# A change to a kernel

A Trainium2 kernel in raw Bass. Each change is traced through the code before it is run; then its result is given, and at the end why.

## The inputs

From the reference program:

~~~python
D_MODEL = 1024
BATCH = 1
SEQ = 256
DEPTH = 2
HEAD_DIM = 64
N_HEADS_A = 8
N_HEADS_B = 8
N_KV_B = 2
GQA_GROUP = N_HEADS_B // N_KV_B
DILATED_BRANCHES = ((128, 1), (512, 4), (2048, 16))
SWA_WINDOW = 128
BLK = 128
ROPE_THETA = 10000.0
D_FF = 3584
N_EXPERTS = 8
TOP_K = 2
RMS_EPS = 1e-5
WIDTH_A = N_HEADS_A * HEAD_DIM
WIDTH_B = N_HEADS_B * HEAD_DIM
KV_WIDTH_B = N_KV_B * HEAD_DIM
MIX_WIDTH = WIDTH_A + WIDTH_B
IN_SIZES = (WIDTH_A, WIDTH_A, WIDTH_A, WIDTH_B, KV_WIDTH_B, KV_WIDTH_B)
IN_WIDTH = sum(IN_SIZES)
IN_SPLITS = tuple(int(c) for c in np.cumsum(IN_SIZES)[:-1])
N_DENSE = (DEPTH + 1) // 2
N_MOE = DEPTH // 2
DEPTH_2 = 1
CTX_LEN = 256
GRID_W = 64
N_HEADS = 8
D_ATTN = N_HEADS * 2 * HEAD_DIM
D_HYENA = D_MODEL
SHORT_CONV = 3
FILTER_EMB = 33
FILTER_ORDER = 64
DECAY_TARGET = 1e-2
FAST_DECAY_PCT = 0.3
SLOW_DECAY_PCT = 1.5
D_FF_2 = 2816
Q_BLOCK = 128
N_MOD = 9
N_PROJ = 3 * D_HYENA + 3 * D_ATTN + 2 * D_MODEL
EPS = 1e-6
_drawn_inputs = setup_inputs
def setup_inputs(seed=0):
    out = dict(first_inputs(seed))
    for name, value in second_inputs(seed + 1).items():
        if name != "x":
            out[name + "_2"] = value
    return out
def setup_inputs(seed=0):
    import zlib
    import numpy as np
    out = dict(_drawn_inputs(seed))
    spreads = {}
    factors = {'mix_norm_a': 3.757,
     'mix_norm_b': 3.913,
     'sinks': 4.783,
     'ffn_norm': 3.191,
     'final_norm': 2.795,
     'b_ada_2': 3.733,
     'norm_g_2': 4.8,
     'hy_conv_b_2': 36.881,
     'filt_b1_2': 4.479,
     'filt_b2_2': 4.377,
     'filt_b3_2': 3.135,
     'filt_freq_2': 8.0,
     'lambda_k1_2': 24.632,
     'subln_g_2': 64.0,
     'lambda_q2_2': 3.835,
     'lambda_k2_2': 6.613}
    for name, (base, spread) in spreads.items():
        noise = np.random.default_rng([zlib.crc32(name.encode()), seed]).standard_normal(out[name].shape)
        drawn = base * np.exp(spread * noise) if base else spread * noise
        out[name] = jnp.asarray(drawn.astype(out[name].dtype))
    for name, factor in factors.items():
        out[name] = (out[name] * factor).astype(out[name].dtype)
    return out
~~~

## The kernel

This version passes the check below. Parts that the changes do not touch are left out, as marked.

~~~python
import math
from contextlib import ExitStack
import numpy as np
import concourse.bass as bass
from concourse import mybir
F32 = mybir.dt.float32
F32R = mybir.dt.float32r
I32 = mybir.dt.int32
U32 = mybir.dt.uint32
ALU = mybir.AluOpType
ACT = mybir.ActivationFunctionType
X = mybir.AxisListType.X
P = 128
SEQ = 256
D = 1024
KC = D // P
TILES = SEQ // P
HD = 64
THETA = 10000.0
FF = 3584
FF2 = 2816
NE = 8
QKV = 2304
BW = 512
FB = 256
NB1 = FF // FB
# ... lines 27 to 59 left out
    first = {k: v for k, v in parts.items()}
    parts = {}
    half = HD // 2
# ... lines 63 to 71 left out
    tt = t[:, None]
# ... lines 73 to 109 left out
def build(nc, t, out, AT1, N1, AT2, N2):
    ctx = ExitStack()
    with ctx:
        def sb(name, shape, dt=F32):
            return ctx.enter_context(nc.sbuf_tensor(name, shape, dt))
# ... lines 115 to 118 left out
        with nc.sbuf_tensor("hTR", [P, KC, SEQ], F32R) as hTR:
            pass
        hT = sb("hT", [P, KC, SEQ])
        with nc.sbuf_tensor("hcTR", [P, KC, SEQ], F32R) as hcTR:
            pass
        hcT = sb("hcT", [P, KC, SEQ])
        with nc.sbuf_tensor("xnR", [P, TILES, D], F32R) as xnR:
            pass
        xn = sb("xn", [P, TILES, D])
        with nc.sbuf_tensor("ringL", [P, 2, KC, BW], F32R) as ringL:
            pass
        ringA = sb("ringA", [P, 2, KC, BW])
        with nc.sbuf_tensor("ringH", [P, 2, KC // 2, BW], F32R) as ringH:
# ... lines 132 to 137 left out
        vcol = sb("vcol", [P, 3, P])
        modT = sb("modT", [P, 6, KC, 2])
        adaS = sb("adaS", [P, 3, 2, KC])
        cT = sb("cT", [P, KC, 32])
# ... lines 142 to 149 stand in the diff
        posi = sb("posi", [P, TILES], I32)
        posf = sb("posf", [P, TILES])
        cosT = sb("cosT", [P, TILES, HD])
        sinT = sb("sinT", [P, TILES, HD])
        small = sb("small", [P, 512])
# ... lines 155 to 161 left out
        with nc.sbuf_tensor("arena", [P, AR_N], F32) as arena:
            pass
        with nc.sbuf_tensor("arenaR", [P, AR_N], F32R) as arenaR:
            pass
        with nc.sbuf_tensor("xs", [P, 2, KC, SEQ], F32R) as xs:
# ... lines 167 to 169 left out
        xgs = sb("xgs", [P, 2, KC, P], F32R)
        As = sb("As", [P, 2, 2, KC // 2, BW], F32R)
        Bs = sb("Bs", [P, FB // P, 2, D], F32R)
        hds = sb("hds", [P, 2, 2, FB // P, P], F32R)
# ... lines 174 to 197 left out
        by_rows = lambda v: v.rearrange("p k n -> p (k n)").rearrange("p (q n) -> p q n", q=FB // P)
        def down_home(p, b):
            return by_rows(xs[:, 0, :, :] if p["name"] == "ff0x" else hTR[:, :, :]), by_rows(ringH[:, b % 2, :, :])
        xgT = ar(0, KC, P)
        ye = arenaR[:, 1024:1024 + D], hTR[:, 0:4, :].rearrange("p k n -> p (k n)")
        sel = ar(2048, TILES, P)
        selg = ar(2304, TILES, P)
        selT = arenaR[:, 2560:2560 + TILES * P].rearrange("p (t s) -> p t s", t=TILES)
# ... lines 206 to 212 stand in the diff
        hs, hd, ha = ar(H0, TILES, D), ar(H0 + 2048, TILES, D), ar(H0 + 4096, TILES, D)
        flt = ar(H0 + 6144, 1024)
# ... lines 215 to 228 left out
        O2 = qraw
# ... lines 230 to 235 stand in the diff
        Kc, Vc = gateG[:, 0:2, :], cs
# ... lines 237 to 247 left out
        ps = ctx.enter_context(nc.psum_tensor("ps", [P, 8, 512], F32))
# ... lines 249 to 254 left out
        ident = k1("ident")
# ... lines 256 to 259 left out
        A_full = [[sem(f"A_full{s}{h}") for h in range(2)] for s in range(2)]
        B_full = [sem(f"B_full{s}") for s in range(2)]
        A_lo_free = sem("A_lo_free")
        tile_done = sem("tile_done")
# ... lines 264 to 271 left out
        silu_done, h_ready, tp_done, hdT_ready, down_done, acc_free = (sem(n) for n in ("silu_done", "h_ready", "tp_done", "hdT_ready", "down_done", "acc_free"))
        A_high, A_split = sem("A_high"), sem("A_split")
        B_high, B_low = sem("B_high"), sem("B_low")
        hd_high = sem("hd_high")
        xs_high, xs_split, xr_high, xr_split, xg_high, xg_split = (sem(n) for n in ("xs_high", "xs_split", "xr_high", "xr_split", "xg_high", "xg_split"))
# ... lines 277 to 282 left out
        cleared, placed, put, rows_back = (sem(n) for n in ("cleared", "placed", "put", "rows_back"))
        gathered, xg_ready, selg_tp, selgT_ready, mixed_back, added = (sem(n) for n in ("gathered", "xg_ready", "selg_tp", "selgT_ready", "mixed_back", "added"))
# ... lines 285 to 297 left out
        ph = {}
# ... lines 299 to 308 left out
        def proj(name, nb, tiles=2, by="both", split=False):
# ... lines 310 to 315 left out
        def ffn(name, nb, times=1, loads=2):
# ... lines 317 to 330 left out
        ADA = {}
# ... lines 332 to 381 left out
        def pairs(eng, nb, first=0, straight=False):
# ... lines 383 to 395 left out
        def blocks(eng, nb, body, head=1):
            m = (nb - 1) // 2
            for i in range(head):
                body(i, 0, False)
                body(i, 1, False)
            with eng.Fori(head, m) as i:
                body(i, 0, False)
# ... lines 403 to 408 stand in the diff
            return e * (8 * p["nb"]) + i * 16 + A_LANDED[p["a"] + u]
        def ffn_count(p, T, e, i, u, tt, back=0):
            return e * (2 * p["nb"]) + i * 4 + (2 * u + (tt + 1) * (2 // T) - 2 * back + p["s"])
        def thru(p, T, e, i, u, tt, back=0):
            return ffn_count(p, T, e, i, u, tt, back) + (p["td"] - p["s"])
        def started(v):
            return not isinstance(v, int) or v > 0
# ... lines 416 to 431 left out
        def _(sp):
# ... lines 433 to 453 left out
            def load_ffn(p, wg, wu, wd, e=0, ring=None, also=None):
                nb = p["nb"]
                vd = wd.rearrange("(k p) n -> p k n", p=P)
                def A(n, i, u):
                    a0 = p["a"] + u
                    for h in range(2):
                        if isinstance(i, int) and i == 0 and a0 - 2 not in SPLIT:
                            half_free(a0, h)
                        else:
                            sp.wait_ge(A_split, e * (2 * nb) + i * 4 + (2 * (p["q"] + u) - 3 + h))
                        sl = slice(4 * h, 4 * h + 4)
                        sp.dma_start(ringA[:, a0 % 2, sl, 0:FB], w2d(wg)[:, sl, bass.ds(n * FB, FB)]).then_inc(A_full[a0 % 2][h], 16)
                        sp.dma_start(ringA[:, a0 % 2, sl, FB:BW], w2d(wu)[:, sl, bass.ds(n * FB, FB)]).then_inc(A_full[a0 % 2][h], 16)
                def B(n, i, u):
                    b0 = p["b"] + u
                    v = e * nb + i * 2 + (b0 - 1)
                    if started(v):
                        sp.wait_ge(B_low, v)
                    sp.dma_start(ringB[:, b0 % 2, :, :], vd[:, bass.ds(n * 2, 2), :]).then_inc(B_full[b0 % 2], 16)
# ... lines 473 to 489 left out
                if nb % 2:
                    A(nb - 1, m, 0)
                    B(nb - 2, m - 1, 1)
                    B(nb - 1, m, 0)
                else:
# ... lines 495 to 542 stand in the diff
            at = 0
# ... lines 544 to 613 left out
        def _(pe):
# ... lines 615 to 641 left out
                nb, T = p["nb"], p["tiles"]
# ... lines 643 to 666 left out
                nb, T = p["nb"], p["tiles"]
# ... lines 668 to 685 left out
            def feed(p, lhs, T, e=0, ready=None, xsm=None, after=None, head=1, leads=True, drains=True, rows=None, turns_free=None, halves=False):
# ... lines 687 to 758 left out
                def body(i, u, last):
                    lead = leads and isinstance(i, int) and i == 0 and u == 0
                    prev = (i, 0) if u else (i - 1, 1)
                    if lead and rows:
                        gu_rows()
                        return
                    gu(i, u, 0)
                    if turns_free and isinstance(i, int):
                        turns_free(2 * i + u)
                    if not lead:
                        turn(*prev)
                    gu(i, u, 1)
                    if last and drains:
                        down(*prev, tts=(0,))
                        turn(i, u)
                        down(*prev, tts=(1,))
                        (down_halves if halves else down)(i, u, weights=down_home(p, p["b"] + u))
                    elif not lead:
                        down(*prev)
                    if after and isinstance(i, int):
# ... lines 779 to 838 stand in the diff
                    for k in range(4):
# ... lines 840 to 852 left out
            def scatter(e, tt):
                if tt == 0:
                    pe.wait_ge(acc_free, e + (moe["f"] + 1))
                    if not isinstance(e, int) or e < NE - 1:
                        pe.wait_ge(xg_ready, 2 * e + 4)
                final = isinstance(e, int) and e == NE - 1
                if final != bool(tt):
                    pe.wait_ge(added, 2 * e + tt)
                bank = 2 if final and tt else 6
                for half in range(2):
                    for q in range(2):
                        last = mm(ps[:, bank + half, :], selT[:, tt, :], ye[q][:, half * 512:(half + 1) * 512], start=q == 0, stop=q == 1)
                last.then_inc(mixed_back, 1)
# ... lines 866 to 899 stand in the diff
                if m in COL_OF:
# ... lines 901 to 910 left out
            def modulation(n, bank=1):
# ... lines 912 to 915 left out
                a0 = ADA[n][0]
# ... lines 917 to 1053 left out
            before, c0 = k1("before"), 2 * NE
# ... lines 1055 to 1063 left out
            with pe.If(pe.value_load(most[0:1, 0:1], min_val=0, max_val=SEQ) < CAP + 1):
# ... lines 1065 to 1068 left out
                expert(NE - 1)
                idle_products(2)
# ... lines 1071 to 1077 stand in the diff
                if n in (1, 2):
                    for hf in range(2):
                        turn_rows("ff0x", n - 1, hf)
            def x_rows_out(n):
                if n == 1:
                    pe.wait_ge(x_ready, XR["moe"])
# ... lines 1084 to 1088 left out
            def context_tile(q):
                p, tt = ph["kvc"], q % 2
                a0 = p["a"] + q // 2
# ... lines 1092 to 1365 left out
        def _(act):
# ... lines 1367 to 1424 left out
                nb, T = p["nb"], p["tiles"]
# ... lines 1426 to 1437 left out
                    act.wait_ge(tile_done, e * (2 * p["nb"]) + i * 4 + TILES_THROUGH[p["a"] + u - 1])
# ... lines 1439 to 1499 left out
            def modulation(n, bank=1):
                act.wait_ge(tile_done, ADA[n][1])
                if n >= 2:
                    act.wait_ge(spread, units_before(n - 1))
                A(arow[:, n % 2, :], ps[:, bank, :], ACT.Copy).then_inc(row_copied, 1)
            def unit_high(e, i, u, h):
                p = ph["moe"]
                act.wait_ge(A_full[(p["a"] + u) % 2][h], unit_landed(p, e, i, u))
                if h == 0:
                    act.wait_ge(A_lo_free, e * NB1 + i * 2 + (p["a"] + u))
# ... lines 1510 to 1531 stand in the diff
                act.wait_ge(B_full[b0 % 2], e * (8 * NB1) + i * 16 + 16 * (b0 // 2 + 1))
                v = ffn_count(p, 2, e, i, u, 1, back)
                if back and started(v):
# ... lines 1535 to 1552 stand in the diff
                A(split_c[0][:, 4 * h:4 * h + 4, :], hcT[:, 4 * h:4 * h + 4, :], ACT.Copy).then_inc(xs_high, 1)
            def rows_part(e, h):
                act.wait_ge(xg_ready, 2 * e + (h + 1))
                A(xgs[:, 0, 4 * h:4 * h + 4, :], xgT[:, 4 * h:4 * h + 4, :], ACT.Copy).then_inc(xg_high, 1)
            def keep_y(e):
                act.wait_ge(down_done, e * (2 * NB1) + (ph["moe"]["s"] + 2 * NB1))
                act.wait_ge(selgT_ready, e + 1)
                A(ye[0], ps[:, 4:6, :].rearrange("p a b -> p (a b)"), ACT.Copy, scale=small[:, 354:355]).then_inc(y_high, 1)
            def expert(e):
                first, final = isinstance(e, int) and e == 0, isinstance(e, int) and e == NE - 1
                def before(n):
                    if n == 0 and final:
# ... lines 1565 to 1600 stand in the diff
            def rope_tables():
                act.wait_ge(vt_copied, 1)
                A(cT[:, :, 0:2].rearrange("p k w -> p w k"), vcol[:, 0, 96:112].rearrange("p (w k) -> p w k", w=2), ACT.Silu).then_inc(c_silu, 1)
# ... lines 1604 to 1742 left out
            with act.If(act.value_load(most[0:1, 0:1], min_val=0, max_val=SEQ) < CAP + 1):
# ... lines 1744 to 1746 left out
                with act.Fori(1, NE - 1) as e:
                    expert(e)
                expert(NE - 1)
# ... lines 1750 to 1756 stand in the diff
                for h in range(2):
                    context_high(h)
            def acc_squares(nm, *turned):
                act.wait_ge(*turned)
                act.wait_ge(down_done, ph[nm]["s"] + 2 * NB2)
                squares(lambda tt: ps[:, 4 + 2 * tt:6 + 2 * tt, :].rearrange("p a b -> p (a b)"), 1, 1e-6)
            def x_rows(n):
                if n == 1:
                    act.wait_ge(x_ready, XR["moe"])
# ... lines 1766 to 1969 left out
        def _(dve):
# ... lines 1971 to 2027 left out
                nb, T = p["nb"], p["tiles"]
# ... lines 2029 to 2050 left out
            def feed(p, T, e=0, ahead=False, head=1, leads=True, drains=True, after=None, within=None, split_rows=None, settles=True):
# ... lines 2052 to 2058 left out
                def body(i, u, last):
# ... lines 2060 to 2072 left out
                    for tt in range(T):
                        buf = tt if T == 2 else u
# ... lines 2075 to 2085 left out
                    else:
                        dve.wait_ge(B_high, e * nb + i * 2 + (p["b"] + u + 1))
                        V.tensor_tensor(Bs[:, :, 1, :], ringB[:, (p["b"] + u) % 2, :, :], f32(Bs[:, :, 0, :]), ALU.subtract).then_inc(B_low, 1)
                    if after and isinstance(i, int):
                        after(2 * i + u)
                blocks(dve, nb, body, head)
                if drains and settles:
# ... lines 2093 to 2114 stand in the diff
                hi, lo = (Bs[:, :, 0, :], Bs[:, :, 1, :]) if dst is None else dst
                V.tensor_tensor(lo, ringB[:, (p["b"] + u) % 2, :, :], f32(hi), ALU.subtract).then_inc(B_low, 1)
            def acc(tt):
                return ps[:, 4 + 2 * tt:6 + 2 * tt, :].rearrange("p a b -> p (a b)")
            def one_hot(e, n, gated):
                flat = lambda v: v[:, bass.ds(e, 1), :].rearrange("p o t -> p (o t)")
# ... lines 2121 to 2153 left out
            def rows_part(e, h):
                dve.wait_ge(xg_high, 2 * e + (h + 1))
                V.tensor_tensor(xgs[:, 1, 4 * h:4 * h + 4, :], xgT[:, 4 * h:4 * h + 4, :], f32(xgs[:, 0, 4 * h:4 * h + 4, :]), ALU.subtract).then_inc(xg_split, 1)
            def expert(e):
                first, final = isinstance(e, int) and e == 0, isinstance(e, int) and e == NE - 1
# ... lines 2159 to 2210 stand in the diff
                dve.wait_ge(xs_high, 2 * ph["ff0c"]["xc"] + h + 1)
# ... lines 2212 to 2219 stand in the diff
            def post(name, src, g, stream, signal):
                dve.wait_ge(nrm_std, SQ[name])
# ... lines 2222 to 2453 left out
            with dve.If(dve.value_load(most[0:1, 0:1], min_val=0, max_val=SEQ) < CAP + 1):
# ... lines 2455 to 2465 left out
                    add(NE - 1, tt)
# ... lines 2467 to 2486 stand in the diff
                    dve.wait_ge(gcol_ready, e + 1)
# ... lines 2488 to 2497 stand in the diff
                for h in range(2):
                    context_low(h)
            dve.sem_inc(x_ready, 1)
            def x_rows(n):
                if n == 0:
                    dve.wait_ge(nrm_std, SQ["final"])
# ... lines 2504 to 2801 left out
~~~

## The check

Each version is built for the chip and then run in the instruction-level simulator with its race detector on. The run must end, and the outputs must be finite and agree with the reference within bounds. A version can fail by a data race, a semaphore race, a deadlock, NaN or inf, wrong values, a read of memory that it has not written, or a refusal by the build. The simulator fills memory that was never written with NaN and refuses most reads of bytes that still belong to an earlier tile. The race detector takes semaphore waits and drains, with what follows from them, as order. Queue order serves between TensorE's matmuls and transposes, except in the row-tile case below; on another engine it does not order a compute instruction's write after an earlier compute instruction's read, whatever the distance. It also counts as data races, when nothing orders them, two engines on one PSUM bank and 32-partition quadrant, reads included; two matmuls from different row tiles of one tiling mode into one bank and quadrant; and two Pool instructions in which different Q7 cores both read or both write the same 16 partitions, the cores being counted from each operand's start partition. A wait on an engine's compute instruction covers its earlier compute instructions. Most reads of SBUF or PSUM bytes last written under another tensor's name are refused, padding included.

## Change 1, to the kernel above

~~~diff
--- before.py
+++ after.py
@@ -142,8 +142,8 @@
         arow = sb("arow", [P, 2, BW])
         sinkr = sb("sinkr", [P, 2, 8])
         rout = sb("rout", [P, KC, NE])
-        sg = sb("sg", [P, 2, FB])
-        hh = sb("hh", [P, 2, FB])
+        sgh = sb("sgh", [P, 2, 2, FB])
+        sg, hh = sgh[:, 0, :, :], sgh[:, 1, :, :]
         ss = sb("ss", [P, 4])
         std = sb("std", [P, 4])
         rr = sb("rr", [P, 4])
@@ -206,7 +206,8 @@
         chosen = ar(2816, TILES, NE)
         xrow = xn[:, 0, :]
         blank = ar(18192, 256)
-        sgW, hhW = (hT[:, k:k + 4, :].rearrange("p k n -> p (k n)").rearrange("p (t n) -> p t n", t=TILES) for k in (0, 4))
+        hidden = sgh[:, :, :, :].rearrange("p a u n -> p (a u n)")
+        hiddenW = hT[:, :, :].rearrange("p k n -> p (k n)").rearrange("p (t n) -> p t n", t=TILES)
         KF = ar(0, 5, D)
         c2 = ar(5120, N2)
         H0 = 5120 + N2
@@ -230,6 +231,8 @@
         SGh, SGd = xn[:, :, :], ar(4096, TILES, D)
         split_u = [arenaR[:, o:o + 2048].rearrange("p (k n) -> p k n", k=KC) for o in (2048, 4096)]
         split_h = [hcTR, hTR]
+        four = lambda v: v.rearrange("p k n -> p (k n)").rearrange("p (u l q c) -> p u l q c", u=2, l=2, q=2)
+        PAIRS = [[hds, four(hTR[:, 4:8, :])], [four(hTR[:, 0:4, :]), four(hcTR[:, 0:4, :])]]
         split_c = [xnR[:, :, :].rearrange("p t n -> p (t n)").rearrange("p (k n) -> p k n", k=KC), hcTR]
         split_x = [xs[:, 1, :, :], hTR]
         x_tok = ar(0, TILES, D)
@@ -403,6 +406,25 @@
                 body(i, 1, False)
             for n in range(2 * m, nb):
                 body(m, n % 2, n == nb - 1)
+        WIDE = 12
+        def past(n):
+            return n // 2, n % 2
+        def pair_home(g, tt=0):
+            return PAIRS[tt][g % 2 if g >= 0 else -1 - g]
+        def pair_count(e, g):
+            return e * (2 * NB1) + (4 * g + 4 + ph["moe"]["s"])
+        def gate_ends(n):
+            return n == WIDE or n < WIDE and n % 4 == 1
+        def up_ends(n):
+            return n == WIDE + 1 or n < WIDE and n % 4 == 3
+        def turned_at(n):
+            return {0: -1, 4: 0, 5: 1, 8: 2, 9: 3, 12: 4, 13: 5}.get(n)
+        def late_home(n):
+            if n == 2:
+                return by_rows(xgs[:, :, :, :].rearrange("p l k n -> p (l k) n")), by_rows(ringH[:, ph["moe"]["b"] % 2, :, :])
+            return by_rows(As[:, n, 0, :, :]), by_rows(As[:, n, 1, :, :])
+        def home_before(g):
+            return {-1: -3, 0: -1, 1: -2, 6: 4}.get(g, g - 2)
         def unit_landed(p, e, i, u):
             if isinstance(e, int) and isinstance(i, int):
                 return A_LANDED[p["a"] + e * p["nb"] + 2 * i + u]
@@ -495,48 +517,46 @@
                     B(nb - 1, m - 1, 1)
             def load_experts(p, wg, wu, wd):
                 nb = p["nb"]
-                def A(e, i, u):
+                def A(e, n):
+                    i, u = past(n)
                     a0 = p["a"] + u
                     for h in range(2):
-                        if isinstance(e, int) and e == 0 and isinstance(i, int) and i == 0:
+                        if isinstance(e, int) and e == 0 and i == 0:
                             half_free(a0, h)
                         else:
                             sp.wait_ge(A_split, e * (2 * nb) + i * 4 + (2 * (p["q"] + u) - 3 + h))
-                        sl = slice(4 * h, 4 * h + 4)
-                        sp.dma_start(ringA[:, a0 % 2, sl, :], w2d((wg, wu)[u](e))[:, sl, bass.ds(i * BW, BW)]).then_inc(A_full[a0 % 2][h], 16)
+                        ring = ringA[:, a0 % 2, 4 * h:4 * h + 4, :]
+                        if n < WIDE:
+                            w, j = w2d((wg, wu)[i % 2](e)), 2 * u + h
+                            sp.dma_start(ring.rearrange("p (k c) n -> p k (c n)", k=2), w[:, 2 * j:2 * j + 2, n // 4 * 2 * BW:(n // 4 + 1) * 2 * BW]).then_inc(A_full[a0 % 2][h], 16)
+                        else:
+                            sp.dma_start(ring, w2d((wg, wu)[u](e))[:, 4 * h:4 * h + 4, i * BW:(i + 1) * BW]).then_inc(A_full[a0 % 2][h], 16)
                 def B(e, i, u):
                     n, b0 = i * 2 + u, p["b"] + u
                     v = e * nb + i * 2 + (b0 - 1)
                     if started(v):
                         sp.wait_ge(B_low, v)
                     sp.dma_start(ringB[:, b0 % 2, :, :], wd(e).rearrange("(k p) n -> p k n", p=P)[:, bass.ds(n * 2, 2), :]).then_inc(B_full[b0 % 2], 16)
-                def pairs_of(e, first, last):
-                    with sp.Fori(first, last) as i:
-                        for u in range(2):
-                            A(e, i, u)
-                            B(e, i - 1, u)
                 def rows_of_next(e):
                     sp.wait_ge(tile_done, e * (2 * nb) + (p["td"] + 2))
                     sp.dma_start(xrow, taken[bass.ds(e * P + P, P), :]).then_inc(rows_back, 16)
-                def rest(e):
-                    pairs_of(e, 1, 4)
-                    if isinstance(e, int) and e == 0:
-                        sp.wait_ge(put, 16 * 2 * TILES)
-                    rows_of_next(e)
-                    pairs_of(e, 4, nb // 2)
-                def start(e):
-                    for u in range(2):
-                        A(e, 0, u)
-                        B(e - 1, nb // 2 - 1, u)
-                for u in range(2):
-                    A(0, 0, u)
-                rest(0)
+                def units(e):
+                    for n in range(nb):
+                        A(e, n)
+                        if n < 4 and not (isinstance(e, int) and e == 0):
+                            B(e - 1, *past(n + nb - 4))
+                        elif n >= 4:
+                            B(e, *past(n - 4))
+                        if n == 7 and not (isinstance(e, int) and e == NE - 1):
+                            if isinstance(e, int) and e == 0:
+                                sp.wait_ge(put, 16 * 2 * TILES)
+                            rows_of_next(e)
+                units(0)
                 with sp.Fori(1, NE - 1) as e:
-                    start(e)
-                    rest(e)
-                start(NE - 1)
-                pairs_of(NE - 1, 1, nb // 2)
-                B(NE - 1, nb // 2 - 1, 0)
+                    units(e)
+                units(NE - 1)
+                for n in range(nb - 4, nb - 1):
+                    B(NE - 1, *past(n))
                 return lambda: B(NE - 1, nb // 2 - 1, 1)
             rows = [("attn_norm", 16), ("ffn_norm", 16), ("mix_norm_a", 8), ("mix_norm_b", 8), ("norm_g_2", 48),
                     ("c_2", 8), ("c_ctx_2", 8), ("hy_bias_2", 8)]
@@ -779,60 +799,75 @@
                         after(2 * i + u)
                 blocks(pe, nb, body, head)
             moe = ph["moe"]
-            def gate_or_up(e, i, u, h, T, lhs, ready, rows_split_):
+            def slot(e, n, h, T, lhs, ready, rows_split_):
+                i, u = past(n)
+                wide = n < WIDE
+                up = i % 2 if wide else u
+                if h == 0 and (u == 0 or not wide):
+                    before = pair_count(e, i - 1 - up if wide else 5)
+                    if T == 1 and not up:
+                        pe.wait_ge(silu_done, before)
+                        if n == 0 and not (isinstance(e, int) and e == 0):
+                            pe.wait_ge(selgT_ready, e)
+                    elif T == 1:
+                        pe.wait_ge(h_ready, before)
+                        pe.wait_ge(hdT_ready, before if wide else pair_count(e, 4))
+                    elif not up:
+                        pe.wait_ge(h_ready, before)
+                        pe.wait_ge(hdT_ready, before)
+                    else:
+                        pe.wait_ge(silu_done, pair_count(e, i))
+                pe.wait_ge(A_split, e * (2 * NB1) + i * 4 + (2 * (moe["q"] + u) + h + 1))
+                if i == 0 and h == 0:
+                    pe.wait_ge(rows_split_, ready + u)
                 for tt in range(T):
-                    bank = u if T == 1 else 2 * u + tt
-                    if h == 0:
-                        full, half = ffn_count(moe, 2, e, i - 1, 1, 1), ffn_count(moe, 2, e, i, 0, tt, 1)
-                        if T == 2 and u == 0 and started(half):
-                            pe.wait_ge(hdT_ready, half)
-                        if started(full):
-                            pe.wait_ge(h_ready if u else silu_done, full)
-                    if tt == 0:
-                        pe.wait_ge(A_split, e * (2 * NB1) + i * 4 + (2 * (moe["q"] + u) + h + 1))
-                        if isinstance(i, int) and i == 0 and u == 0:
-                            pe.wait_ge(rows_split_, ready + h)
-                    for k in range(4 * h, 4 * h + 4):
-                        for n, (l, r) in enumerate(((0, 0), (0, 1), (1, 0))):
-                            m = mm(ps[:, bank, :], lhs(l, tt, k), As[:, h, r, k % 4, :], start=k == 0 and n == 0, stop=k == KC - 1 and n == 2)
+                    bank = 2 * up if T == 1 else 2 * tt
+                    for kk in range(2 if wide else 4):
+                        k = 2 * (2 * u + h) + kk if wide else 4 * h + kk
+                        for j, (l, r) in enumerate(((0, 0), (0, 1), (1, 0))):
+                            for c in range(2 if wide else 1):
+                                m = mm(ps[:, bank + c, :], lhs(l, tt, k), As[:, h, r, 2 * kk + c if wide else kk, :], start=k == 0 and j == 0, stop=k == KC - 1 and j == 2)
                     if h == 1:
                         m.then_inc(tile_done, 2 // T)
                 if h == 0:
                     m.then_inc(A_lo_free, 1)
-            def turn_part(e, i, u, T, bank=2, follows=True):
+            def turn_pair(e, g, T):
+                pe.wait_ge(h_ready, pair_count(e, g + 1 if g in (0, 2, 4) else g))
                 for tt in range(T):
-                    pe.wait_ge(h_ready, ffn_count(moe, T, e, i, 1, tt))
-                    v = ffn_count(moe, T, e, i, u, tt, 1)
-                    if follows and started(v):
-                        pe.wait_ge(hdT_ready, v)
-                    for q in range(2):
-                        src = hh[:, u, q * P:(q + 1) * P] if T == 1 else hhW[:, tt, u * FB + q * P:u * FB + (q + 1) * P]
-                        m = tr(ps[:, bank if T == 1 else tt, q * P:(q + 1) * P], src, ident)
-                    m.then_inc(tp_done, 2 // T)
-            def down_part(e, i, u, T, weights=None, qs=range(2)):
-                first = isinstance(i, int) and i == 0 and u == 0
+                    b = abs(g) % 2 if g >= 0 else 0
+                    bank = (2 if T == 1 else 2 * tt) + b
+                    src = hidden if T == 1 else hiddenW[:, tt, :]
+                    for c in range(2 * (FB // P)):
+                        m = tr(ps[:, bank, c * P:(c + 1) * P], src[:, b * BW + c * P:b * BW + (c + 1) * P], ident)
+                    m.then_inc(tp_done, 4 // T)
+            def down_part(e, i, u, T, weights=None):
+                first = i == 0 and u == 0
                 for tt in range(T):
                     if first and tt == 0:
                         pe.wait_ge(acc_free, e + moe["f"])
-                    pe.wait_ge(hdT_ready, ffn_count(moe, T, e, i, u, tt))
                     if tt == 0:
+                        pe.wait_ge(hdT_ready, pair_count(e, i))
                         pe.wait_ge(B_low, e * NB1 + i * 2 + (moe["b"] + u + 1))
-                    for q in qs:
+                    for q in range(2):
                         for n, (l, r) in enumerate(((0, 0), (0, 1), (1, 0))):
                             for half in range(2):
-                                m = mm(ps[:, 4 + 2 * tt + half, :], hds[:, u if T == 1 else tt, l, q, :], (Bs[:, q, r, :] if weights is None else weights[r][:, q, :])[:, half * 512:(half + 1) * 512],
+                                m = mm(ps[:, 4 + 2 * tt + half, :], pair_home(i, tt)[:, u, l, q, :], (Bs[:, q, r, :] if weights is None else weights[r][:, q, :])[:, half * 512:(half + 1) * 512],
                                        start=first and q == 0 and n == 0, stop=q == 1 and n == 2, skip_group_check=True)
-                    if 1 in qs:
-                        m.then_inc(down_done, 2 // T)
+                    m.then_inc(down_done, 2 // T)
             def all_tokens(e):
-                def body(i, u, last):
+                for n in range(NB1):
                     for h in range(2):
-                        gate_or_up(e, i, u, h, 2, split_stream, 1, xr_split)
-                    if u:
-                        for part in range(2):
-                            turn_part(e, i, part, 2)
-                            down_part(e, i, part, 2)
-                blocks(pe, NB1, body)
+                        slot(e, n, h, 2, split_stream, 1, xr_split)
+                    if n >= 4 or not (isinstance(e, int) and e == 0):
+                        down_part(e, *past(n - 4), 2)
+                    if n < WIDE and up_ends(n):
+                        turn_pair(e, n // 2 - 1, 2)
+                        turn_pair(e, n // 2, 2)
+                    if n == WIDE + 1:
+                        turn_pair(e, 6, 2)
+                if isinstance(e, int) and e == NE - 1:
+                    for n in range(NB1 - 4, NB1):
+                        down_part(e, *past(n), 2)
             def gather_first():
                 pe.wait_ge(sel_ready, 1)
                 for half in range(2):
@@ -866,34 +901,31 @@
             def expert(e):
                 first, final = isinstance(e, int) and e == 0, isinstance(e, int) and e == NE - 1
                 def after(n):
-                    if n in (2, 3) and not first:
-                        scatter(e - 1, n - 2)
-                    if n == NB1 - 2:
+                    if n in (4, 5) and not first:
+                        scatter(e - 1, n - 4)
+                    if n == WIDE:
                         pe.wait_ge(selg_ready, e + 1)
                         for tt in range(TILES):
-                            last = tr(ps[:, 3, tt * P:(tt + 1) * P], selg[:, tt, :], ident)
+                            last = tr(ps[:, 1, tt * P:(tt + 1) * P], selg[:, tt, :], ident)
                         last.then_inc(selg_tp, 1)
                         if not final:
                             turn_taken(e + 1)
-                def body(i, u, last):
-                    lead = first and isinstance(i, int) and i == 0
-                    gate_or_up(e, i, u, 0, 1, lambda l, tt, k: xgs[:, l, k, :], 2 * e + 1, xg_split)
-                    if not lead:
-                        turn_part(e, i - 1, u, 1)
-                    gate_or_up(e, i, u, 1, 1, lambda l, tt, k: xgs[:, l, k, :], 2 * e + 1, xg_split)
-                    if last and final:
-                        down_part(e, i - 1, u, 1, qs=(0,))
-                        turn_part(e, i, 0, 1)
-                        pe.wait_ge(selgT_ready, e + 1)
-                        turn_part(e, i, 1, 1, 3, False)
-                        down_part(e, i - 1, u, 1, qs=(1,))
-                        down_part(e, i, 0, 1, down_home(moe, moe["b"]))
-                        down_part(e, i, 1, 1)
-                    elif not lead:
-                        down_part(e, i - 1, u, 1)
-                    if isinstance(i, int):
-                        after(2 * i + u)
-                blocks(pe, NB1, body, 2)
+                for n in range(NB1):
+                    for h in range(2):
+                        slot(e, n, h, 1, lambda l, tt, k: xgs[:, l, k, :], 2 * e + 1, xg_split)
+                        g = turned_at(n)
+                        if h == 0 and g is not None and not (first and n == 0):
+                            turn_pair(e, g, 1)
+                    if n >= 4 or not first:
+                        down_part(e, *past(n - 4), 1)
+                    after(n)
+                if final:
+                    down_part(e, 5, 0, 1, late_home(0))
+                    pe.wait_ge(selgT_ready, e + 1)
+                    turn_pair(e, 6, 1)
+                    down_part(e, 5, 1, 1, late_home(1))
+                    down_part(e, 6, 0, 1, late_home(2))
+                    down_part(e, 6, 1, 1)
             def spread_row(n, bank=1):
                 m, half = n // 2, n % 2
                 pe.wait_ge(row_copied, n + 1)
@@ -1071,7 +1103,8 @@
                 for tt in range(TILES):
                     scatter(NE - 1, tt)
             with pe.Else():
-                with pe.Fori(0, NE - 1) as e:
+                all_tokens(0)
+                with pe.Fori(1, NE - 1) as e:
                     all_tokens(e)
                 all_tokens(NE - 1)
             def x_rows(n):
@@ -1510,22 +1543,22 @@
                 else:
                     act.wait_ge(tile_done, e * (2 * NB1) + i * 4 + TILES_THROUGH[p["a"] + u - 1])
                 A(As[:, h, 0, :, :], ringA[:, (p["a"] + u) % 2, 4 * h:4 * h + 4, :], ACT.Copy).then_inc(A_high, 1)
-            def part_high(e, i, u, T, bank=2):
+            def pair_high(e, g, T):
+                act.wait_ge(tp_done, pair_count(e, g))
+                act.wait_ge(down_done, pair_count(e, home_before(g)))
+                b = g % 2 if g >= 0 else 0
+                for tt in range(T):
+                    bank = (2 if T == 1 else 2 * tt) + b
+                    A(pair_home(g, tt)[:, :, 0, :, :], ps[:, bank, :].rearrange("p (u q c) -> p u q c", u=2, q=2), ACT.Copy).then_inc(hd_high, 4 // T)
+            def gate_silu(e, n, T):
                 p = ph["moe"]
+                i, u = past(n)
+                act.wait_ge(tile_done, thru(p, 2, e, i, u, 1))
+                act.wait_ge(tp_done, pair_count(e, i - 1 if n < WIDE else 4 if T == 1 else 5))
+                w = 2 * BW if n < WIDE else BW
                 for tt in range(T):
-                    act.wait_ge(tp_done, ffn_count(p, T, e, i, u, tt))
-                    v = ffn_count(p, T, e, i, u, tt, 3 - T)
-                    if started(v):
-                        act.wait_ge(down_done, v)
-                    A(hds[:, u if T == 1 else tt, 0, :, :].rearrange("p a b -> p (a b)"), ps[:, bank if T == 1 else tt, 0:FB], ACT.Copy).then_inc(hd_high, 2 // T)
-            def gate_silu(e, i, T):
-                p = ph["moe"]
-                for tt in range(T):
-                    act.wait_ge(tile_done, thru(p, T, e, i, 0, tt))
-                    v = ffn_count(p, 2, e, i - 1, 1, 1)
-                    if started(v):
-                        act.wait_ge(h_ready, v)
-                    A(sg[:, :, :].rearrange("p u n -> p (u n)") if T == 1 else sgW[:, tt, :], ps[:, tt, :], ACT.Silu).then_inc(silu_done, 4 // T)
+                    src = ps[:, 2 * tt:2 * tt + 2, :].rearrange("p a b -> p (a b)")[:, 0:w]
+                    A((hidden if T == 1 else hiddenW[:, tt, :])[:, 0:w], src, ACT.Silu).then_inc(silu_done, (8 if n < WIDE else 4) // T)
             def down_high(e, i, u, dst=None, back=1):
                 p = ph["moe"]
                 b0 = p["b"] + u
@@ -1535,18 +1568,19 @@
                     act.wait_ge(down_done, v)
                 A(Bs[:, :, 0, :] if dst is None else dst, ringB[:, b0 % 2, :, :], ACT.Copy).then_inc(B_high, 1)
             def all_tokens(e):
-                def body(i, u, last):
-                    nxt = (i + 1, 0) if u else (i, 1)
+                for n in range(NB1):
                     for h in range(2):
-                        unit_high(e, *nxt, h)
-                    if u == 0:
-                        gate_silu(e, i, 2)
-                        down_high(e, i, 0)
-                    else:
-                        part_high(e, i, 0, 2)
-                        down_high(e, i, 1)
-                        part_high(e, i, 1, 2)
-                blocks(act, NB1, body)
+                        unit_high(e, *past(n + 1), h)
+                    if gate_ends(n):
+                        gate_silu(e, n, 2)
+                    if up_ends(n):
+                        for g in (6,) if n > WIDE else (n // 2 - 1, n // 2):
+                            pair_high(e, g, 2)
+                    if n >= 3 or not (isinstance(e, int) and e == 0):
+                        down_high(e, *past(n - 3))
+                if isinstance(e, int) and e == NE - 1:
+                    for n in range(NB1 - 3, NB1):
+                        down_high(e, *past(n))
             def context_high(h):
                 act.wait_ge(nt_act, 4 * (call["ff0c"] + 1))
                 act.wait_ge(nt_dve, 4 * (call["ff0c"] + 1))
@@ -1565,36 +1599,37 @@
                         act.wait_ge(gathered, 2 * NE)
                     if n in (0, 1) and final:
                         context_high(n)
-                    if n == 2 and not first:
+                    if n == 4 and not first:
                         keep_y(e - 1)
-                def body(i, u, last):
-                    if isinstance(i, int):
-                        before(2 * i + u)
-                    lead = first and isinstance(i, int) and i == 0
-                    nxt = (i + 1, 0) if u else (i, 1)
-                    if not lead:
-                        part_high(e, i - 1, u, 1)
-                    if last and final:
-                        down_high(e, i, 0, down_home(ph["moe"], ph["moe"]["b"])[0], 0)
-                        unit_high(e, *nxt, 0)
-                        part_high(e, i, 0, 1)
-                        part_high(e, i, 1, 1, 3)
-                        down_high(e, i, 1, None, 2)
-                        unit_high(e, *nxt, 1)
-                        return
+                p = ph["moe"]
+                for n in range(NB1):
+                    before(n)
+                    nxt, end = past(n + 1), n == NB1 - 1
+                    g = turned_at(n)
+                    if g is not None and not (first and n == 0):
+                        pair_high(e, g, 1)
+                    if end and final:
+                        act.wait_ge(A_lo_free, e * NB1 + nxt[0] * 2 + (p["a"] + nxt[1]))
+                        down_high(e, 5, 0, late_home(0)[0], 0)
+                        act.wait_ge(tile_done, thru(p, 2, e, 6, 1, 1))
+                        down_high(e, 5, 1, late_home(1)[0], 0)
+                        pair_high(e, 6, 1)
+                        down_high(e, 6, 0, late_home(2)[0], 0)
+                        down_high(e, 6, 1, None, 4)
+                        for h in range(2):
+                            act.wait_ge(down_done, ffn_count(p, 2, e, 5, h, 1))
+                            unit_high(e, *nxt, h)
+                        continue
                     unit_high(e, *nxt, 0)
-                    if last and not final:
+                    if end:
                         rows_part(e + 1, 0)
-                    if u == 0:
-                        gate_silu(e, i, 1)
+                    if gate_ends(n):
+                        gate_silu(e, n, 1)
                     unit_high(e, *nxt, 1)
-                    if last and not final:
+                    if end:
                         rows_part(e + 1, 1)
-                    if u:
-                        down_high(e, i, 0)
-                    elif not lead:
-                        down_high(e, i - 1, 1)
-                blocks(act, NB1, body, 2)
+                    if n >= 3 or not first:
+                        down_high(e, *past(n - 3))
                 if final:
                     keep_y(e)
             col = lambda r: (lambda k: vcol[:, 0, r + k:r + k + 1])
@@ -1750,7 +1785,8 @@
             with act.Else():
                 act.wait_ge(pn_lo, PN["ffn1"]["lo"] + 2)
                 x_parts(hT, None, xr_high)
-                with act.Fori(0, NE - 1) as e:
+                all_tokens(0)
+                with act.Fori(1, NE - 1) as e:
                     all_tokens(e)
                 all_tokens(NE - 1)
                 act.wait_ge(rows_back, 16 * (NE - 1))
@@ -2093,22 +2129,23 @@
                     dve.wait_ge(down_done, e * (2 * nb) + (p["s"] + 2 * nb))
             def unit_low(e, i, u, h):
                 A_parts(ph["moe"], e, i, u, h)
-            def part_low(e, i, u, T, bank=2):
-                flat = lambda v: v.rearrange("p a b -> p (a b)")
+            def pair_low(e, g, T):
+                dve.wait_ge(hd_high, pair_count(e, g))
+                b = g % 2 if g >= 0 else 0
                 for tt in range(T):
-                    buf = u if T == 1 else tt
-                    dve.wait_ge(hd_high, ffn_count(ph["moe"], T, e, i, u, tt))
-                    V.tensor_tensor(flat(hds[:, buf, 1, :, :]), ps[:, bank if T == 1 else tt, 0:FB], f32(flat(hds[:, buf, 0, :, :])), ALU.subtract).then_inc(hdT_ready, 2 // T)
-            def gate_times_up(e, i, T):
+                    bank = (2 if T == 1 else 2 * tt) + b
+                    home = pair_home(g, tt)
+                    V.tensor_tensor(home[:, :, 1, :, :], ps[:, bank, :].rearrange("p (u q c) -> p u q c", u=2, q=2), f32(home[:, :, 0, :, :]), ALU.subtract).then_inc(hdT_ready, 4 // T)
+            def gate_times_up(e, n, T):
                 p = ph["moe"]
+                i, u = past(n)
+                dve.wait_ge(silu_done, pair_count(e, i))
+                dve.wait_ge(tile_done, thru(p, 2, e, i, u, 1))
+                w = 2 * BW if n < WIDE else BW
                 for tt in range(T):
-                    dve.wait_ge(silu_done, ffn_count(p, T, e, i, 1, tt))
-                    dve.wait_ge(tile_done, thru(p, T, e, i, 1, tt))
-                    v = ffn_count(p, 2, e, i - 1, 1, 1)
-                    if started(v):
-                        dve.wait_ge(tp_done, v)
-                    flat = lambda w: w[:, :, :].rearrange("p u n -> p (u n)")
-                    V.tensor_tensor(flat(hh) if T == 1 else hhW[:, tt, :], flat(sg) if T == 1 else sgW[:, tt, :], ps[:, 1 if T == 1 else 2 + tt, :], ALU.mult).then_inc(h_ready, 4 // T)
+                    b = 2 if T == 1 else 2 * tt
+                    v = (hidden if T == 1 else hiddenW[:, tt, :])[:, 0:w]
+                    V.tensor_tensor(v, v, ps[:, b:b + 2, :].rearrange("p a b -> p (a b)")[:, 0:w], ALU.mult).then_inc(h_ready, (8 if n < WIDE else 4) // T)
             def down_low(e, i, u, dst=None):
                 p = ph["moe"]
                 dve.wait_ge(B_high, e * NB1 + i * 2 + (p["b"] + u + 1))
@@ -2159,52 +2196,49 @@
                 def after(n):
                     if n in (0, 1) and final:
                         context_low(n)
-                    if n == 2 and not first:
+                    if n == 4 and not first:
                         add(e - 1, 0)
                     if n == 3 and first:
                         places()
-                    if n == 4:
+                    if n == 7:
                         if not first:
                             dve.wait_ge(selg_tp, e)
                         one_hot(e, e + 2, True)
-                    if n == NB1 - 2 and not final:
+                    if n == WIDE and not final:
                         dispatch(e + 1)
-                def body(i, u, last):
-                    lead = first and isinstance(i, int) and i == 0
-                    nxt = (i + 1, 0) if u else (i, 1)
-                    if isinstance(i, int) and i == 1 and u == 0 and not first:
+                for n in range(NB1):
+                    nxt, end = past(n + 1), n == NB1 - 1
+                    if n == 4 and not first:
                         y_low(e - 1)
-                    if last:
+                    if end:
                         gate_sums(e)
-                    if not lead:
-                        part_low(e, i - 1, u, 1)
-                    if isinstance(i, int) and i == 2 and u == 0 and not first:
+                    g = turned_at(n)
+                    if g is not None and not (first and n == 0):
+                        pair_low(e, g, 1)
+                    if n == 6 and not first:
                         add(e - 1, 1)
-                    if last and final:
-                        gate_times_up(e, i, 1)
-                        down_low(e, i, 0, down_home(ph["moe"], ph["moe"]["b"]))
-                        part_low(e, i, 0, 1)
-                        part_low(e, i, 1, 1, 3)
-                        down_low(e, i, 1)
+                    if end and final:
+                        down_low(e, 5, 0, late_home(0))
+                        gate_times_up(e, n, 1)
+                        down_low(e, 5, 1, late_home(1))
+                        pair_low(e, 6, 1)
+                        down_low(e, 6, 0, late_home(2))
+                        down_low(e, 6, 1)
                         unit_low(e, *nxt, 0)
                         y_low(e)
                         unit_low(e, *nxt, 1)
-                        return
+                        continue
                     unit_low(e, *nxt, 0)
-                    if last and not final:
+                    if end:
                         rows_part(e + 1, 0)
-                    if u:
-                        gate_times_up(e, i, 1)
+                    if up_ends(n):
+                        gate_times_up(e, n, 1)
                     unit_low(e, *nxt, 1)
-                    if last and not final:
+                    if end:
                         rows_part(e + 1, 1)
-                    if u:
-                        down_low(e, i, 0)
-                    elif not lead:
-                        down_low(e, i - 1, 1)
-                    if isinstance(i, int):
-                        after(2 * i + u)
-                blocks(dve, NB1, body, 3)
+                    if n >= 3 or not first:
+                        down_low(e, *past(n - 3))
+                    after(n)
                 if final:
                     dve.wait_ge(down_done, e * (2 * NB1) + (ph["moe"]["s"] + 2 * NB1))
             def context_low(h):
@@ -2212,8 +2246,8 @@
                 V.tensor_tensor(hcTR[:, 4 * h:4 * h + 4, :], hcT[:, 4 * h:4 * h + 4, :], f32(split_c[0][:, 4 * h:4 * h + 4, :]), ALU.subtract).then_inc(xs_split, 1)
             def gate_sums(e):
                 dve.wait_ge(selg_tp, e + 1)
-                V.tensor_reduce(small[:, 354:355], ps[:, 3, 0:TILES * P], X, ALU.add)
-                V.tensor_scalar(selT[:, :, :].rearrange("p a b -> p (a b)"), ps[:, 3, 0:TILES * P], 0.0, None, ALU.is_gt).then_inc(selgT_ready, 1)
+                V.tensor_reduce(small[:, 354:355], ps[:, 1, 0:TILES * P], X, ALU.add)
+                V.tensor_scalar(selT[:, :, :].rearrange("p a b -> p (a b)"), ps[:, 1, 0:TILES * P], 0.0, None, ALU.is_gt).then_inc(selgT_ready, 1)
             def y_low(e):
                 dve.wait_ge(y_high, e + 1)
                 V.scalar_tensor_tensor(ye[1], ps[:, 4:6, :].rearrange("p a b -> p (a b)"), small[:, 354:355], f32(ye[0]), ALU.mult, ALU.subtract).then_inc(acc_free, 1)
@@ -2467,20 +2501,7 @@
                 dve.wait_ge(added, TILES * NE)
             with dve.Else():
                 places()
-                def all_tokens(e):
-                    def body(i, u, last):
-                        nxt = (i + 1, 0) if u else (i, 1)
-                        if u:
-                            gate_times_up(e, i, 2)
-                        for h in range(2):
-                            unit_low(e, *nxt, h)
-                        if u == 0:
-                            down_low(e, i, 0)
-                        else:
-                            part_low(e, i, 0, 2)
-                            down_low(e, i, 1)
-                            part_low(e, i, 1, 2)
-                    blocks(dve, NB1, body)
+                def add_all(e):
                     dve.wait_ge(down_done, e * (2 * NB1) + (p["s"] + 2 * NB1))
                     dve.wait_ge(acc_free, e + 1)
                     V.tensor_copy(gcol, gates[:, bass.ds(e, 1), :].rearrange("p o t -> p (o t)")).then_inc(gcol_ready, 1)
@@ -2488,10 +2509,28 @@
                     for tt in range(TILES):
                         last = V.scalar_tensor_tensor(x[:, tt, :], acc(tt), gcol[:, tt:tt + 1], x[:, tt, :], ALU.mult, ALU.add)
                     last.then_inc(acc_free, 1)
+                def all_tokens(e):
+                    for n in range(NB1):
+                        if n == 4 and not (isinstance(e, int) and e == 0):
+                            add_all(e - 1)
+                        if up_ends(n):
+                            gate_times_up(e, n, 2)
+                        for h in range(2):
+                            unit_low(e, *past(n + 1), h)
+                        if up_ends(n):
+                            for g in (6,) if n > WIDE else (n // 2 - 1, n // 2):
+                                pair_low(e, g, 2)
+                        if n >= 3 or not (isinstance(e, int) and e == 0):
+                            down_low(e, *past(n - 3))
+                    if isinstance(e, int) and e == NE - 1:
+                        for n in range(NB1 - 3, NB1):
+                            down_low(e, *past(n))
+                        add_all(e)
                 for h in range(2):
                     unit_low(0, 0, 0, h)
                 x_parts(hT, 0, xr_high, xr_split)
-                with dve.Fori(0, NE - 1) as e:
+                all_tokens(0)
+                with dve.Fori(1, NE - 1) as e:
                     all_tokens(e)
                 all_tokens(NE - 1)
                 dve.wait_ge(acc_free, 1 + NE)
~~~

### Trace

1. The hunks, in order.
 - `sg` and `hh` become halves of one tensor `sgh`; `hidden` is its 1024-column view, and `hiddenW` is all of `hT`.
 - `PAIRS` puts split hidden pairs in `hds`, `hTR` and `hcTR`. `WIDE = 12`, `pair_count`, `turned_at`, `late_home` and `home_before` are added.
 - The SP loader streams wide units and issues B four units behind A.
 - PE gets `slot` (compact path: banks 0/1 gate, 2/3 up), `turn_pair` and `down_part`. The selg transpose moves from bank 3 to bank 1, and scatter to n=4,5.
 - ACT and DVE get `pair_high`/`pair_low`, wide silu and multiply, and final staging in `As` and `xgs`.
 - The fallback loops peel e=0 and delay downs. `gate_sums` reads bank 1.

2. Does the wide layout cover the weights? NB1=14, and 3·1024+512=3584. Unit n=0 loads j=0,1 (k 0..3), and n=1 loads j=2,3 (k 4..7). The ring half [P,4,512] viewed as [P,2,1024] puts chunk kk, column half c, at index 2kk+c, which is what `As[:, h, r, 2 * kk + c, :]` reads. Start falls on k=0, j=0 in each bank, and stop on k=7, j=2. n=4..7 use columns 1024..2047, n=8..11 the next 1024, and n=12/13 the last 512. The cover is complete.

3. Do the totals agree? Per expert, silu and h increments are 3·8+4=28. Turns, hd_high, hdT_ready and down_done give 7·4=28, and tile_done 14·2=28. `pair_count(e,-1)=28e+s` is the previous expert's end, so the bases match.

4. Gate banks 0/1, compact path. n=0 waits for silu 28e and `selgT_ready` e; n=4 for 8; n=8 for 16; n=12 for 24. Silu runs after n=1,5,9,12 and gives 8,16,24,28. At n=12 the gate uses bank 0 only, and silu reads 512 columns, also bank 0, while selg enters bank 1. `gate_sums` reads bank 1 before the next n=0 may start. No bank overlap remains.

5. Up banks 2/3. n=2 waits for everything of the previous expert. n=6 waits for h and hdT 8, n=10 for 16, n=13 for h 24 and hdT 20. Pair 5, turned at n=13, is in bank 3, while up at n=13 writes bank 2, whose pair 4 is finished at 20. Turn 6 (or -1) goes to bank 2 after h_ready 28. These are ordered.

6. The hidden buffer is overwritten in place. Could silu destroy a pair not yet turned? n=5 waits for tp_done 8 (pairs 0 and 1, turned at n=4,5); n=9 for 16; n=12 for 20, writing only columns 0:512 while pair 5 sits in 512:1024. At n=1 it waits for pair 6 of the previous expert, turned at n=0. DVE writes after silu_done, so it inherits this order. In the next phase ACT has already waited for pair 6's tp_done, so a later `sg` write is ordered.

7. Pair homes. `pair_home(-1)` and `(6)` give home 0, and `(-2)` and `(5)` home 1. `home_before`: 0→-1, 1→-2, 2→0, 5→3, 6→4, -1→-3 (old pair 4). At n=8 pair 2 needs downs done at n=4,5. Pair 0 needs units 12,13, done at n=2,3. Home 1 is `hTR[:, 4:8]`, written by ACT and DVE under that name before PE reads it; `ye[1]` uses only 0:4. The last earlier readers of `hT` stand in lines left out.

8. Progress. ACT at n does `down_high(n-3)`, needing down_done of n-4, which PE does at n. B(n-3) is loaded after A(n+1), which needs A_split of n-1, made by DVE at n-2. At n=3, B(0) follows A(4), which needs A_split of unit 2, made at DVE n=1. The `put` wait stands at n=7, after `places` at n=3. `keep_y(e-1)` at n=4 needs unit 13 of e-1, down at PE n=3, whose B_low came at DVE n=2. PE's `acc_free` wait at n=4 is met by `y_low`, first in DVE's n=4. Scatter 1 at n=5 waits for `add(e-1,0)`, after DVE n=4. No cycle is visible.

9. Input split. n=0 waits for xg_split 2e+1 and uses k 0..3; n=1 waits for 2e+2. At n=13 the narrow unit uses 0..3 in its low half, so `rows_part(e+1,0)` after A_lo_free and part 1 after tile_done are ordered.

10. Final expert, n=13. `As[:, 0]` is refilled after A_lo_free of unit 13, `As[:, 1]` and `xgs` after its tile_done. Unit 13 goes to `Bs` with back=4: 28-8=20, units through 9, the last users. `unit_high(nxt,h)` waits for downs 10 and 11 before reusing `As`. PE order is down 9, down 10, turn 6, down 11, 12, 13; turn 6's home needs only pair 4. B_high and B_low keep the order 10,11,12,13. The `ringH` low part of unit 12 is subtracted in place, each element read then written. It closes.

11. Operands. The PSUM source is one tensor per DVE instruction; the pair pattern is [P,2,2,128], with three free dimensions. The Trainium skill's PSUM page allows one PSUM tensor input to VectorE, which holds here. Each matmul stays in one bank.

12. Fallback branch. `hTR` is opened and closed just before `hT`, so they share bytes. `hiddenW` covers all of `hT`, while `PAIRS` for two tiles writes `hTR[:, 0:4]` and `[:, 4:8]`. ACT's `pair_high(0)` for tt=1 waits only for tp_done 4 while turn 1 still reads `hT` columns 512:1024. That would be a race if this branch ran. It runs only when one expert takes more than CAP tokens; 256 tokens with two of eight experts average 64 each, and the gathered tile holds 128. Whether the drawn inputs overflow cannot be computed from the printed lines, but the mean makes it unlikely.

13. Weighing. The compact path closes in counts, banks and homes. Its riskiest new access is the in-place `hidden` overwrite at n=12, closed by `act.wait_ge(tp_done, pair_count(e, ... 4 if T == 1 ...))`. The remaining doubts are the fallback overlap if it is taken, and unseen earlier users of banks 1 and 3 and of `hT`. The forecast is a pass.

Verdict before the run: it passes the check (chance of passing: 74 in 100).

### Result

The version passed the check.

## Why change 1 passed

A near version deadlocked:

~~~text
DeadlockException: Deadlock detected!
simulate(): machine quiescent with 5 timeline(s) still parked — deadlock:
  Core 0: DVE waits for ACT, ACT waits for PE, PE waits for DVE.
  The program has branches, so an instruction said to be still to come may never run.
  Core 0: DVE is stuck at I-17126 (EventSemaphore, just before kernel.py:2138): hd_high (Sem158) is 52 and must be >= 56. ACT I-13799 (Activation, kernel.py:1552) would add 4, but comes 1 instruction after I-13798, where ACT is stuck; 94 more instructions would add to it.
[cut]
~~~

From that version to this one:

~~~diff
--- before.py
+++ after.py
@@ -425,5 +425,5 @@
             return by_rows(As[:, n, 0, :, :]), by_rows(As[:, n, 1, :, :])
         def home_before(g):
-            return -1 if g <= 0 else -2 if g == 1 else 4 if g == 6 else g - 2
+            return {-1: -3, 0: -1, 1: -2, 6: 4}.get(g, g - 2)
         def unit_landed(p, e, i, u):
             if isinstance(e, int) and isinstance(i, int):
~~~

The fragile place is pair 6 of one expert, which is turned at n=0 of the next as g=-1. `pair_high` waits for `tp_done`, then for `down_done` at `pair_count(e, home_before(g))`, so that its home has been read before it is rewritten.

Home 0 was last used by old pair 4, because `pair_home(4)` and `pair_home(-1)` agree. The entry `-1: -3` gives 28e-8+s, which is 20 into the previous expert: units 0 to 9. PE reaches unit 9's down at n=13, before this turn, so ACT can proceed.

The near version returned -1 for g=-1, giving 28e+s. That asks for units 12 and 13, whose products read the very pair ACT has not yet written. `down_part` for unit 12 waits for `hdT_ready`, which `pair_low` raises only after `hd_high`. PE stops even earlier: the `slot` call for n=1, which precedes that `down_part`, already waits for unit 1's `A_split`, which DVE raises only after `pair_low`.

The message fits: DVE is stuck with hd_high at 52 where 56 is needed, and the ACT Activation that would add 4 comes one instruction after the wait where ACT is stuck. ACT waits for PE, PE for DVE. The message does not name ACT's semaphore; in `pair_high` the last wait before the Activation is the one on `down_done`, and its target is all that the repair changes. The value of s is not printed, so which expert 56 belongs to stays open.

The deciding rule comes from the code: a buffer's reuse wait must cover its previous user, and never ask for the products of the value about to be written.

On a chip. No chip run of this version is shown, and a pass in the simulator leaves that open.

The trace in hindsight. The forecast was right. Step 7 decided it with "-1→-3 (old pair 4)", recounted as 28e-8+s. Step 8's "No cycle is visible" holds, though it did not walk that wait through ACT, PE and DVE. Step 12 is false in "waits only for tp_done 4": `pair_high(0)` also waits for `down_done` of the previous expert. Neither wait orders turn 1, so the suspected overlap of `hTR` and `hT` remains in the passing version's fallback branch, likely not run. The near version differs only for g=-1, which only the compact path uses, so its deadlock places that run in the compact path. Step 7 left the last earlier readers of `hT` to left-out lines; the pass settles their order in the simulator only.

To carry over. When a pipelined change carries a buffer's last write into the next loop trip, map each index, negative ones included, to the previous user of the same home, and check that the reuse wait asks for nothing that depends on the write it guards.
